# A change to a kernel

A Trainium2 kernel in Tile for eight cores. Each change is traced through the code before it is run; then its result is given, and at the end why.

## The inputs

From the reference program:

~~~python
D_MODEL = 1024
BATCH = 1
SEQ = 1024
DEPTH = 1
N_ATTN_HEADS = 8
HEAD_DIM = 64
ATTN_WIDTH = N_ATTN_HEADS * HEAD_DIM
N_CONV_GROUPS = 8
CONV_GROUP_DIM = 64
CONV_WIDTH = N_CONV_GROUPS * CONV_GROUP_DIM
CONV_KSIZE = 3
D_FF = 2816
Q_BLOCK = 128
N_SUBLAYERS = 3
N_MOD = 3
EPS = 1e-6
FFN_RES_WEIGHT = 0.5
MIX_IN_WIDTH = 3 * CONV_WIDTH + 3 * ATTN_WIDTH + 2 * D_MODEL
kernel_name = "hybrid_shortconv_stickbreaking_macaron_block"
_drawn_inputs = setup_float32
def setup_float32(seed: int = 0) -> dict:
    key = jax.random.key(0)
    ks = jax.random.split(key, 24)
    f32 = jnp.float32
    L, D = DEPTH, D_MODEL
    def nrm(k, shape, s):
        return jax.random.normal(k, shape, f32) * s
    return {
        "x": nrm(ks[0], (BATCH, SEQ, D), 1.0),
        "c": nrm(ks[1], (BATCH, D), 1.0),
        "w_ada": nrm(ks[2], (L, D, N_SUBLAYERS * N_MOD * D), 0.5 * D ** -0.5),
        "b_ada": nrm(ks[3], (L, N_SUBLAYERS * N_MOD * D), 0.02),
        "norm1_g": 1.0 + nrm(ks[4], (L, D), 0.02),
        "ffn1_w_gu": nrm(ks[5], (L, D, 2 * D_FF), D ** -0.5),
        "ffn1_w_down": nrm(ks[6], (L, D_FF, D), D_FF ** -0.5),
        "norm2_g": 1.0 + nrm(ks[7], (L, D), 0.02),
        "w_mix_in": nrm(ks[8], (L, D, MIX_IN_WIDTH), D ** -0.5),
        "b_merge": nrm(ks[9], (L, 2, D), 0.02),
        "conv_w": nrm(ks[10], (L, CONV_KSIZE, CONV_WIDTH), CONV_KSIZE ** -0.5),
        "w_conv_out": nrm(ks[11], (L, CONV_WIDTH, D), CONV_WIDTH ** -0.5),
        "w_attn_out": nrm(ks[12], (L, ATTN_WIDTH, D), ATTN_WIDTH ** -0.5),
        "w_out": nrm(ks[13], (L, D, D), D ** -0.5),
        "norm3_g": 1.0 + nrm(ks[14], (L, D), 0.02),
        "ffn2_w_gu": nrm(ks[15], (L, D, 2 * D_FF), D ** -0.5),
        "ffn2_w_down": nrm(ks[16], (L, D_FF, D), D_FF ** -0.5),
        "final_g": 1.0 + nrm(ks[17], (D,), 0.02),
    }
def setup_float32(seed=0):
    import zlib
    import numpy as np
    out = dict(_drawn_inputs(seed))
    spreads = {}
    factors = {'norm1_g': 8.0,
     'norm2_g': 7.217,
     'b_merge': 8.0,
     'norm3_g': 64.0,
     'final_g': 8.093,
     'w_attn_out': 3.04}
    for name, (base, spread) in spreads.items():
        noise = np.random.default_rng([zlib.crc32(name.encode()), seed]).standard_normal(out[name].shape)
        drawn = base * np.exp(spread * noise) if base else spread * noise
        out[name] = __import__('jax').numpy.asarray(drawn.astype(out[name].dtype))
    for name, factor in factors.items():
        out[name] = (out[name] * factor).astype(out[name].dtype)
    return out
def setup_inputs():
    return {k: jnp.asarray(v).astype(jnp.bfloat16) for k, v in setup_float32(0).items()}
~~~

## The kernel

This version passes the check below. Lines that stand in the diff are not repeated here, as marked.

~~~python
import concourse.bass as bass
import concourse.tile as tile
from concourse import mybir
BF = mybir.dt.bfloat16
F32 = mybir.dt.float32
ALU = mybir.AluOpType
AF = mybir.ActivationFunctionType
AX = mybir.AxisListType
GROUPS = [list(range(8))]
ALL = ("core_a", "core_b", "hbm")
P = 128
H = 64
EPS = 1e-6
HS = 2816 // 8
HT = ((0, 128), (128, 128), (256, 96))
NEG = -1.0e30
def input_shard_spec():
    return {
        "x": (None, ALL, None),
        "c": (None, ALL),
        "w_ada": (None, ALL, None),
        "ffn1_w_down": (None, ALL, None),
        "ffn2_w_down": (None, ALL, None),
    }
def kernel(tc, ins, outs):
    nc = tc.nc
    pid = nc.sync.partition_id()
    pidv = nc.vector.partition_id()
    paced = []
    def load(out, in_, depth=0, eng=None):
        i = (eng or nc.sync).dma_start(out=out, in_=in_)
        if depth:
            if len(paced) >= depth:
                tc.add_manual_dep(i.ins, paced[-depth].ins.name,
                                  mybir.DependencyInfo(mybir.DependencyClass.Sync, mybir.DependencyReason.DATA),
                                  reason="pace weight loads")
            paced.append(i)
        return i
    with (
        tc.sbuf_pool(name="wp", bufs=1) as wp,
        tc.sbuf_pool(name="ap", bufs=1) as ap,
# ... lines 42 to 47 stand in the diff
        def b2(name):
            return pa.tile([P, 1024], F32, name=name, tag="b2")
        craw = ap.tile([P, 1], BF, name="craw")
        load(craw[:], ins["c"][0, :].rearrange("(p o) -> p o", o=1))
        xr = ap.tile([P, 1024], BF, name="xr", tag="t0")
        load(xr[:], ins["x"][0, :, :])
        wada = wp.tile([P, 9216], BF, name="wada", tag="Wg")
        load(wada[:, 0:2048], ins["w_ada"][0, :, 0:2048])
        vec = ap.tile([P, P], BF, name="vec")
        load(vec[0:72, :], ins["b_ada"][0, :].rearrange("(j p) -> j p", p=P))
        for i, nm in enumerate(("norm1_g", "norm2_g", "norm3_g")):
            load(vec[72 + 8 * i:80 + 8 * i, :], ins[nm][0, :].rearrange("(j p) -> j p", p=P))
        load(vec[96:112, :], ins["b_merge"][0, :, :].rearrange("t (j p) -> (t j) p", p=P), eng=nc.gpsimd)
        load(vec[112:124, :], ins["conv_w"][0, :, :].rearrange("t (j p) -> (t j) p", p=P), eng=nc.gpsimd)
        fgr = ap.tile([8, P], BF, name="fgr")
        load(fgr[:], ins["final_g"][:].rearrange("(j p) -> j p", p=P), eng=nc.gpsimd)
        def load_gu(nm, tag, depth=0):
            w = wp.tile([P, 8, 2, HS], BF, name=nm + "_s", tag=tag)
            src = ins[nm][0, :, :].rearrange("(k p) (g n) -> p k g n", p=P, g=2)
            for k in range(8):
                load(w[:, k, :, :], src[:, k, :, bass.ds(pid * HS, HS)], depth)
            return w
        def load_dn(nm, tag, depth=0):
            w = wp.tile([P, 3, 1024], BF, name=nm + "_s", tag=tag)
            src = ins[nm][0, :, :]
            for t in range(2):
                load(w[:, t, :], src[t * P:(t + 1) * P, :], depth)
            load(w[0:96, 2, :], src[256:352, :], depth)
            return w
        D = 3
        wgu1 = load_gu("ffn1_w_gu", "wgu1")
        wd1 = load_dn("ffn1_w_down", "wd1", D)
        for i in range(2048, 9216, 1024):
            load(wada[:, i:i + 1024], ins["w_ada"][0, :, i:i + 1024], D)
        ident = ap.tile([P, P], BF, name="ident")
        nc.gpsimd.memset(ident[:], 0.0)
        nc.gpsimd.affine_select(out=ident[:], in_=ident[:], pattern=[[-1, P]], compare_op=ALU.not_equal,
                                fill=1.0, base=0, channel_multiplier=1)
        nhalf = ap.tile([P, 1], F32, name="nhalf")
        nc.vector.memset(nhalf[:], -0.5)
        epst = ap.tile([P, 1], F32, name="epst")
        nc.vector.memset(epst[:], EPS)
        ones = ap.tile([P, P], BF, name="ones")
        nc.vector.memset(ones[:], 1.0)
        neg1 = ap.tile([P, P], BF, name="neg1")
# ... lines 93 to 107 stand in the diff
            ps = b1("psada" + tag)
            for j in range(lo, hi):
                nc.tensor.matmul(ps[:, 2 * (j - lo):2 * (j - lo) + 2], lhsT=wada[:, j * P:(j + 1) * P], rhs=chl[:],
                                 start=True, stop=True)
            mine = ap.tile([P, n], F32, name="mine" + tag)
            nc.vector.tensor_reduce(mine[:], ps[:, 0:2 * n].rearrange("p (n t) -> p n t", t=2), AX.X, ALU.add)
            every = ap.tile([P, 8, n], F32, name="every" + tag)
            with tc.collective(replica_groups=GROUPS, shared_outs=[every[:]], sems=1, stream="ada" + tag) as cc:
# ... lines 116 to 122 stand in the diff
            gs = ap.tile([P, 8], F32, name="gs%d" % i)
            nc.vector.scalar_tensor_tensor(gs[:], in0=mod[:, 24 * i + 8:24 * i + 16], scalar=1.0,
                                           in1=vecT[:, 72 + 8 * i:80 + 8 * i], op0=ALU.add, op1=ALU.mult)
            return gs
        def gate_half(i):
# ... lines 128 to 135 stand in the diff
        ms = ap.tile([P, 1], F32, name="ms")
# ... lines 137 to 144 stand in the diff
            nc.tensor.transpose(pst[:, d * P:(d + 1) * P], xn[:, d * P:(d + 1) * P], ident[:])
        xnf = xnT[:].rearrange("p a b -> p (a b)")
        nc.vector.tensor_copy(xnf[:, 0:512], pst[:, 0:512])
        nc.scalar.copy(xnf[:, 512:1024], pst[:, 512:1024])
        xT = ap.tile([P, 8, P], BF, name="xT")
        pst2 = b1("pst2", [P, 1024], BF)
# ... lines 151 to 156 stand in the diff
                incs = []
                for i in range(chunks):
                    s = slice(i * m, (i + 1) * m)
                    incs.append(cc.remote_dma_broadcast_einops(
                        dst[:, n, s, :, :], src[:, s, n * H:(n + 1) * H], remote_sem=cc.sems[i],
                        repeat="R p k f -> S p k R f"))
                for i in range(chunks):
                    cc.wait_inc(cc.sems[i], incs[i], acquire=[dst[:, n, i * m:(i + 1) * m, :, :]])
# ... lines 165 to 171 stand in the diff
        scr = ap.tile([P, 1], F32, name="scr")
        def table(func, after):
            nc.scalar.activation(scr[0:after.shape[0], :], after, func, scale=0.0, bias=epst[0:after.shape[0], :])
        def rows(n):
# ... lines 176 to 188 stand in the diff
        def down(hT, wd, recv, n, name):
            with tc.collective(replica_groups=GROUPS, shared_outs=[recv[:, n, :, :, :]], sems=8, stream=name) as cc:
                incs = []
                for d in range(8):
                    pd = b1("pd")
                    for t, (h0, hn) in enumerate(HT):
                        nc.tensor.matmul(pd[:], lhsT=wd[0:hn, t, d * P:(d + 1) * P], rhs=hT[0:hn, t, n, :],
                                         start=t == 0, stop=t == 2)
                    part = sp.tile([P, 8, H], BF, name="part", tag="part", bufs=8)
                    pf = part[:].rearrange("p a b -> p (a b)")
                    nc.scalar.copy(pf, pd[:])
                    incs.append(cc.remote_dma_broadcast_einops(
# ... lines 201 to 216 stand in the diff
            nc.vector.tensor_tensor(t[:], h[:, :, rs], cols(gs[:], 8, f), ALU.mult)
            return t
        def inverse_rms(sq, inv, rs, after=None):
            f = rs.stop - rs.start
            pss = b1("pss")
            for d in range(8):
                nc.tensor.matmul(pss[:, 0:f], lhsT=ones[:], rhs=sq[:, d, :], start=d == 0, stop=d == 7)
            rt = sp.tile([P, H], F32, name="rt", tag="rt", bufs=2)
            nc.scalar.activation(rt[:, 0:f], pss[:, 0:f], AF.Sqrt, scale=1.0 / 1024, bias=epst[:])
            if after is not None:
                table(after, rt[:, 0:1])
            nc.vector.reciprocal(inv[:, rs], rt[:, 0:f])
        def modulated(n, t, inv, i, u, m=4):
            for c in range(0, 8, m):
                w = sp.tile([P, m, H], F32, name="mw", tag="ccs", bufs=2)
                nc.vector.tensor_tensor(w[:], t[:, c:c + m, :], inv[:, rows(n)].unsqueeze(1).broadcast_to([P, m, H]), ALU.mult)
                nc.vector.tensor_tensor(u[:, c:c + m, rows(n)], w[:], cols(mod[:, 24 * i + c:24 * i + c + m], m, H), ALU.add)
        h1 = ap.tile([P, 8, P], F32, name="h1", tag="hA")
        u2 = ap.tile([P, 8, P], BF, name="u2", tag="umod")
# ... lines 236 to 257 stand in the diff
            load(wcv[:, k, :], wmi[:, k, 0:1536], D)
        wqk = wp.tile([P, 8, 1024], BF, name="wqk", tag="Wqkv_a")
        for k in range(8):
            load(wqk[:, k, :], wmi[:, k, 1536:2560], D)
        wv = wp.tile([P, 8, 512], BF, name="wv", tag="Wqkv_b")
        for k in range(0, 8, 2):
            load(wv[:, k:k + 2, :], wmi[:, k:k + 2, 2560:3072], D)
        wgt = wp.tile([P, 8, 2048], BF, name="wgt", tag="Wg")
        for g in range(2):
            for k in range(8):
                load(wgt[:, k, g * 1024:(g + 1) * 1024], wmi[:, k, 3072 + g * 1024:4096 + g * 1024], D)
        woo = ap.tile([P, 2, 4, 1024], BF, name="woo", tag="A2")
        wco, wao = woo[:, 0, :, :], woo[:, 1, :, :]
        for w, nm in ((wco, "w_conv_out"), (wao, "w_attn_out")):
            src = ins[nm][0, :, :].rearrange("(k p) n -> p k n", p=P)
            for k in range(4):
                load(w[:, k, :], src[:, k, :], D)
        wout = [wp.tile([P, 4, 1024], BF, name="wout0", tag="wgu1"), wp.tile([P, 4, 1024], BF, name="wout1", tag="wd1")]
        src = ins["w_out"][0, :, :].rearrange("(k p) n -> p k n", p=P)
        for k in range(8):
# ... lines 278 to 336 stand in the diff
        vs = ap.tile([P, 8, 64], BF, name="vs")
        nc.vector.tensor_copy(vs[:].rearrange("p a b -> p (a b)"), pv[:])
        qt = ap.tile([P, 8, P], BF, name="qt", tag="t0")
        kt = ap.tile([P, 8, P], BF, name="kt", tag="t1")
        vh = ap.tile([P, 8, 64], BF, name="vh")
        with tc.collective(replica_groups=GROUPS, shared_outs=[qt[:], kt[:], vh[:]], sems=3, stream="qkv") as cc:
            incs = []
            for i, (dst, src) in enumerate(((kt, qks[:, 1, :, :, :]), (qt, qks[:, 0, :, :, :]), (vh, vs[:]))):
                s = src.rearrange("p c t f -> p (c t) f") if i < 2 else src
# ... lines 346 to 353 stand in the diff
        vv = ap.tile([P, 8, 2, 64], BF, name="vv")
        for i in range(2):
            nc.vector.tensor_copy(vv[:, :, i, :], vh[:])
        def banks(lo):
            return [(a, b) for a, b in ((lo, 512), (max(lo, 512), 1024)) if a < b]
        def segs(lo):
            return [(lo, lo + P)] + banks(lo + P)
# ... lines 361 to 373 stand in the diff
            for a, b in segs(lo):
                diag = a == lo
                nc.tensor.matmul(ps[:, a:b], lhsT=kz[:, lo:lo + P], rhs=qf[:, a:b], start=True, stop=not diag)
                if diag:
                    nc.tensor.matmul(ps[:, a:b], lhsT=ident[:], rhs=maskn[:], start=False, stop=True)
            spf = sp.tile([P, 1024], F32, name="spf", tag="spf", bufs=2)
            nc.scalar.activation(spf[:, lo:1024], ps[:, lo:1024], AF.Softplus, scale=0.125)
            nc.vector.scalar_tensor_tensor(dt(j, lo, 1024), in0=ps[:, lo:1024], scalar=0.125, in1=spf[:, lo:1024],
                                           op0=ALU.mult, op1=ALU.subtract)
            nc.gpsimd.tensor_copy(spt(j, lo, 1024), spf[:, lo:1024])
            if j > 0:
# ... lines 385 to 404 stand in the diff
                nc.tensor.matmul(ps[:, a:b], lhsT=ident[:], rhs=dt(j, a, b), start=True, stop=False)
                if a > lo:
                    nc.tensor.matmul(ps[:, a:b], lhsT=neg1[:], rhs=sall(j, a, b), start=False, stop=False)
# ... lines 408 to 429 stand in the diff
            t0 = sp.tile([P, P], F32, name="cv", tag="ccs", bufs=2)
            nc.vector.tensor_scalar(t0[:], vc[:, a, 0:P], vecT[:, 112 + a:113 + a], None, ALU.mult)
            for i in range(1, 3):
                nc.vector.scalar_tensor_tensor(t0[:], in0=vc[:, a, i:P + i], scalar=vecT[:, 112 + 4 * i + a:113 + 4 * i + a],
                                               in1=t0[:], op0=ALU.mult, op1=ALU.add)
            nc.vector.tensor_tensor(yc[:, a, :], cbs[:, a, :], t0[:], ALU.mult)
        def outproj(w, y, n, d0, name):
            ps = b1(name, [P, 4, H])
            for d in range(4):
                for k in range(4):
                    nc.tensor.matmul(ps[:, d, :], lhsT=w[:, k, (d0 + d) * P:(d0 + d + 1) * P], rhs=y[:, k, rows(n)],
                                     start=k == 0, stop=k == 3)
            return ps
# ... lines 443 to 451 stand in the diff
        u3a = wp.tile([P, 2, 8, 8, H], BF, name="u3a", tag="Wconv")
        mg = ap.tile([P, 8, P], BF, name="mg", tag="t1")
# ... lines 454 to 486 stand in the diff
        inv4 = ap.tile([P, P], F32, name="inv4")
        oT = ap.tile([P, 8, P], BF, name="oT", tag="t2")
        oall = [wp.tile([H, 8, 1024], BF, name="oall0", tag="Wg"), wp.tile([32, 8, 1024], BF, name="oall1", tag="Wconv"),
                wp.tile([32, 8, 1024], BF, name="oall2", tag="Wqkv_a")]
        outv = outs[0][0, :, :].rearrange("(r p) d -> p r d", p=P)
# ... lines 492 to 507 stand in the diff
            with tc.collective(replica_groups=GROUPS, shared_outs=[rv], sems=4, stream=name) as cc:
                incs = []
                for c in range(4):
                    pd = b1("pd")
                    for e in range(2):
                        d = 2 * c + e
                        for t, (h0, hn) in enumerate(HT):
                            nc.tensor.matmul(pd[:, e * 256:(e + 1) * 256], lhsT=wd2[0:hn, t, d * P:(d + 1) * P],
                                             rhs=hT2[0:hn, t, 1, :].rearrange("p (r f) -> p r f", f=H)[:, :, q * 32:(q + 1) * 32],
                                             start=t == 0, stop=t == 2)
                    part = sp.tile([P, 8, 2, 32], BF, name="part", tag="part", bufs=8)
                    nc.scalar.copy(part[:], pd[:].rearrange("p (e r f) -> p r e f", e=2, r=8))
                    incs.append(cc.remote_dma_broadcast_einops(
                        rv[:, c, :, :, :], part[:], remote_sem=cc.sems[c], rearrange="R p S e f -> S p R e f"))
                    between(c)
                for c in range(4):
                    cc.wait_inc(cc.sems[c], incs[c], acquire=[rv[:, c, :, :, :]])
            return rv
        def reduce4(q, rv, c, sq):
            ys = b1("ys", [P, 2, 32])
            rs = slice(H + q * 32, H + (q + 1) * 32)
            for r in range(8):
                nc.tensor.matmul(ys[:].rearrange("p a b -> p (a b)"), lhsT=ident[:], rhs=rv[:, c, r, :, :].rearrange("p e f -> p (e f)"),
                                 start=r == 0, stop=r == 7)
            for e in range(2):
                d = 2 * c + e
# ... lines 534 to 549 stand in the diff
        rb = down4(1, "d21b", lambda c: reduce4(0, ra, c, sq4[0]))
        for q, rv in ((0, ra), (1, rb)):
            rs = slice(H + q * 32, H + (q + 1) * 32)
            if q:
                for c in range(4):
# ... lines 555 to 558 stand in the diff
~~~

## The check

Each version is built for the chip and then run in the instruction-level simulator with its race detector on. The run must end, and the outputs must be finite and agree with the reference within bounds. A version can fail by a data race, a semaphore race, a deadlock, NaN or inf, wrong values, a read of memory that it has not written, or a refusal by the build. The simulator fills memory that was never written with NaN and refuses most reads of bytes that still belong to an earlier tile. Tile gives a tile its slot at its first write; tiles of one tag take their slots in the order in which the code first writes them, while other ready work may be reordered; a deadlock over slots is found when the kernel is built. The race detector takes semaphore waits and drains, with what follows from them, as order. Queue order serves between TensorE's matmuls and transposes, except in the row-tile case below; on another engine it does not order a compute instruction's write after an earlier compute instruction's read, whatever the distance. It also counts as data races, when nothing orders them, two engines on one PSUM bank and 32-partition quadrant, reads included; two matmuls from different row tiles of one tiling mode into one bank and quadrant; and two Pool instructions in which different Q7 cores both read or both write the same 16 partitions, the cores being counted from each operand's start partition. A wait on an engine's compute instruction covers its earlier compute instructions. Most reads of SBUF or PSUM bytes last written under another tensor's name are refused, padding included.

## Change 1, to the kernel above

~~~diff
--- before.py
+++ after.py
@@ -42,6 +42,7 @@
         tc.sbuf_pool(name="sp", bufs=3) as sp,
         tc.psum_pool(name="pb", bufs=4) as pb,
         tc.psum_pool(name="pa", bufs=2) as pa,
+        tc.manual_schedule(engines={mybir.EngineType.PE, mybir.EngineType.Activation, mybir.EngineType.DVE}),
     ):
         def b1(name, shape=None, dt=F32):
             return pb.tile(shape or [P, 512], dt, name=name, tag="b1")
@@ -93,15 +94,26 @@
         nc.vector.memset(neg1[:], -1.0)
         zer = ap.tile([P, P], BF, name="zer")
         nc.vector.memset(zer[:], 0.0)
+        hsel = ap.tile([P, 2], F32, name="hsel")
+        nc.vector.memset(hsel[:], 0.0)
+        nc.vector.memset(hsel[0:64, 0:1], 1.0)
+        nc.vector.memset(hsel[64:128, 1:2], 1.0)
+        hmask = ap.tile([P, 1], F32, name="hmask")
+        nc.vector.tensor_copy(hmask[:], hsel[:, bass.ds(pidv % 2, 1)])
+        halo = ap.tile([P, 9, 8], F32, name="halo")
+        nc.vector.memset(halo[:, 0, :], 0.0)
+        tri = ap.tile([P, P], BF, name="tri")
+        nc.gpsimd.affine_select(out=tri[:], in_=neg1[:], pattern=[[-1, P]], compare_op=ALU.is_gt,
+                                fill=0.0, base=0, channel_multiplier=1)
+        maskn = ap.tile([P, P], BF, name="maskn")
+        nc.gpsimd.affine_select(out=maskn[:], in_=zer[:], pattern=[[1, P]], compare_op=ALU.is_gt,
+                                fill=NEG, base=0, channel_multiplier=-1)
         cact = ap.tile([P, 1], F32, name="cact")
         nc.scalar.activation(cact[:], craw[:], AF.Silu)
         chl = ap.tile([P, 2], BF, name="chl")
         nc.vector.tensor_copy(chl[:, 0:1], cact[:])
         nc.vector.tensor_tensor(chl[:, 1:2], cact[:], chl[:, 0:1], ALU.subtract)
-        psv = b1("psv", [P, P], BF)
-        nc.tensor.transpose(psv[:, 0:124], vec[0:124, :], ident[0:124, 0:124])
         vecT = ap.tile([P, 124], F32, name="vecT")
-        nc.vector.tensor_copy(vecT[:], psv[:, 0:124])
         mod = ap.tile([P, 72], F32, name="mod")
         def ada(lo, hi, tag):
             n = hi - lo
@@ -116,7 +128,9 @@
                 (recv,) = cc.sems
                 inc = cc.remote_dma_broadcast_einops(every[:], mine[:], remote_sem=recv, repeat="R p f -> S p R f")
                 cc.wait_inc(recv, inc, acquire=[every[:]])
-            red = ap.tile([P, n], F32, name="red" + tag)
+            return lo, hi, every
+        def ada_sum(lo, hi, every):
+            red = ap.tile([P, hi - lo], F32, name="red%d" % lo)
             nc.vector.tensor_reduce(red[:], every[:].rearrange("p r f -> p f r"), AX.X, ALU.add)
             nc.vector.tensor_tensor(mod[:, lo:hi], red[:], vecT[:, lo:hi], ALU.add)
         def gscale(i):
@@ -128,8 +142,6 @@
             gh = ap.tile([P, 8], F32, name="gh%d" % i)
             nc.vector.tensor_scalar(gh[:], mod[:, 24 * i + 16:24 * i + 24], 0.5, None, ALU.mult)
             return gh
-        ada(0, 16, "a")
-        gs1 = gscale(0)
         junk = sp.tile([P, 1024], BF, name="junk", tag="w2", bufs=2)
         ssq = ap.tile([P, 1], F32, name="ssq")
         nc.scalar.activation(junk[:], xr[:], AF.Square, accum_out=ssq[:])
@@ -137,8 +149,12 @@
         nc.vector.tensor_scalar(ms[:], ssq[:], 1.0 / 1024, EPS, ALU.mult, ALU.add)
         inv1 = ap.tile([P, 1], F32, name="inv1")
         nc.gpsimd.tensor_tensor(inv1[:], ms[:], nhalf[:], ALU.pow)
+        ada_a = ada(0, 16, "a")
+        psv = b1("psv", [P, P], BF)
+        nc.tensor.transpose(psv[:, 0:124], vec[0:124, :], ident[0:124, 0:124])
         xn = ap.tile([P, 1024], BF, name="xn", tag="t1")
         nc.vector.tensor_scalar(xn[:], xr[:], inv1[:, 0:1], None, ALU.mult)
+        nc.vector.tensor_copy(vecT[:], psv[:, 0:124])
         xnT = ap.tile([P, 8, P], BF, name="xnT", tag="t2")
         pst = b1("pst", [P, 1024], BF)
         for d in range(8):
@@ -151,6 +167,12 @@
         for d in range(8):
             nc.tensor.transpose(pst2[:, d * P:(d + 1) * P], xr[:, d * P:(d + 1) * P], ident[:])
         nc.scalar.copy(xT[:].rearrange("p a b -> p (a b)"), pst2[:])
+        psf = b1("psf", [P, 8], BF)
+        nc.tensor.transpose(psf[:], fgr[:], ident[0:8, 0:8])
+        ada_sum(*ada_a)
+        gs1 = gscale(0)
+        fgT = ap.tile([P, 8], F32, name="fgT")
+        nc.vector.tensor_copy(fgT[:], psf[:])
         def gather(src, dst, n, chunks, name):
             m = 8 // chunks
             with tc.collective(replica_groups=GROUPS, shared_outs=[dst[:, n, :, :, :]], sems=chunks, stream=name) as cc:
@@ -165,7 +187,7 @@
         xna = ap.tile([P, 2, 8, 8, H], BF, name="xna", tag="A2")
         for n in range(2):
             gather(xnT, xna, n, 4, "xg%d" % n)
-        for n in range(2):
+        def mod1(n):
             for k in range(8):
                 v = xna[:, n, k, :, :].rearrange("p r f -> p (r f)")
                 nc.vector.tensor_scalar(v, v, gs1[:, k:k + 1], mod[:, k:k + 1], ALU.mult, ALU.add)
@@ -176,13 +198,15 @@
             return slice(n * H, (n + 1) * H)
         def cols(v, m, f):
             return v.unsqueeze(2).broadcast_to([P, m, f])
-        def gate_up(u, wgu, hT, n, t):
+        def gate_up(u, wgu, hT, n, t, hook=None):
             h0, hn = HT[t]
             pg, pu = b1("pg"), b1("pu")
             for g, ps in ((0, pg), (1, pu)):
                 for k in range(8):
                     nc.tensor.matmul(ps[0:hn, :], lhsT=wgu[:, k, g, h0:h0 + hn],
                                      rhs=u[:, n, k, :, :].rearrange("p r f -> p (r f)"), start=k == 0, stop=k == 7)
+                if g == 0 and hook is not None:
+                    hook()
             sg = sp.tile([P, 512], F32, name="sg", tag="spf", bufs=2)
             nc.scalar.activation(sg[0:hn, :], pg[0:hn, :], AF.Silu)
             nc.vector.tensor_tensor(hT[0:hn, t, n, :], pu[0:hn, :], sg[0:hn, :], ALU.mult)
@@ -201,16 +225,16 @@
                         recv[:, n, d, :, :], part[:], remote_sem=cc.sems[d], rearrange="R p S f -> S p R f"))
                 for d in range(8):
                     cc.wait_inc(cc.sems[d], incs[d], acquire=[recv[:, n, d, :, :]])
-        def residual(n, recv, h, hprev, gh):
-            sq = sp.tile([P, 8, H], BF, name="sq", tag="sq", bufs=2)
-            for d in range(8):
+        def residual(n, recv, h, hprev, gh, sq, ds):
+            for d in ds:
                 ysum = sp.tile([P, H], F32, name="ysum", tag="ysum", bufs=2)
                 nc.vector.tensor_reduce(ysum[:], recv[:, n, d, :, :].rearrange("p r f -> p f r"), AX.X, ALU.add)
                 nc.vector.scalar_tensor_tensor(h[:, d, rows(n)], in0=ysum[:], scalar=gh[:, d:d + 1],
                                                in1=hprev[:, d, rows(n)], op0=ALU.mult, op1=ALU.add)
                 if d % 2:
                     nc.scalar.activation(sq[:, d - 1:d + 1, :], h[:, d - 1:d + 1, rows(n)], AF.Square)
-            return sq
+        def new_sq():
+            return sp.tile([P, 8, H], BF, name="sq", tag="sq", bufs=2)
         def scaled(h, gs, rs):
             f = rs.stop - rs.start
             t = sp.tile([P, 8, f], F32, name="hn", tag="w2", bufs=2)
@@ -236,22 +260,26 @@
         inv2 = ap.tile([P, P], F32, name="inv2")
         hT1 = ap.tile([P, 3, 2, 512], BF, name="hT1", tag="hT")
         recv1 = ap.tile([P, 2, 8, 8, H], BF, name="recv1", tag="A4")
-        for t in range(3):
+        mod1(0)
+        for t in range(2):
             gate_up(xna, wgu1, hT1, 0, t)
-        ada(16, 72, "b")
+        mod1(1)
+        gate_up(xna, wgu1, hT1, 0, 2)
+        ada_b = ada(16, 72, "b")
+        down(hT1, wd1, recv1, 0, "d10")
+        gate_up(xna, wgu1, hT1, 1, 0)
+        ada_sum(*ada_b)
         gh1, gh2, gh3 = gate_half(0), gate_half(1), gate_half(2)
         gs2, gs3 = gscale(1), gscale(2)
-        down(hT1, wd1, recv1, 0, "d10")
-        sq = residual(0, recv1, h1, xT, gh1)
-        gate_up(xna, wgu1, hT1, 1, 0)
+        sq = new_sq()
+        residual(0, recv1, h1, xT, gh1, sq, range(0, 4))
+        gate_up(xna, wgu1, hT1, 1, 1)
+        residual(0, recv1, h1, xT, gh1, sq, range(4, 8))
         hs = scaled(h1, gs2, rows(0))
-        inverse_rms(sq, inv2, rows(0), AF.Silu)
+        gate_up(xna, wgu1, hT1, 1, 2)
+        inverse_rms(sq, inv2, rows(0))
         modulated(0, hs, inv2, 1, u2)
-        gate_up(xna, wgu1, hT1, 1, 1)
-        gate_up(xna, wgu1, hT1, 1, 2)
-        table(AF.Sqrt, hT1[0:96, 2, 1, 0:1])
         down(hT1, wd1, recv1, 1, "d11")
-        sq = residual(1, recv1, h1, xT, gh1)
         wmi = ins["w_mix_in"][0, :, :].rearrange("(k p) n -> p k n", p=P)
         wcv = wp.tile([P, 8, 1536], BF, name="wcv", tag="Wconv")
         for k in range(8):
@@ -278,59 +306,62 @@
             load(wout[k // 4][:, k % 4, :], src[:, k, :], D)
         wgu2 = load_gu("ffn2_w_gu", "Wqkv_a", D)
         wd2 = load_dn("ffn2_w_down", "Wqkv_b", D)
-        tri = ap.tile([P, P], BF, name="tri")
-        nc.gpsimd.affine_select(out=tri[:], in_=neg1[:], pattern=[[-1, P]], compare_op=ALU.is_gt,
-                                fill=0.0, base=0, channel_multiplier=1)
-        maskn = ap.tile([P, P], BF, name="maskn")
-        nc.gpsimd.affine_select(out=maskn[:], in_=zer[:], pattern=[[1, P]], compare_op=ALU.is_gt,
-                                fill=NEG, base=0, channel_multiplier=-1)
-        psf = b1("psf", [P, 8], BF)
-        nc.tensor.transpose(psf[:], fgr[:], ident[0:8, 0:8])
-        fgT = ap.tile([P, 8], F32, name="fgT")
-        nc.vector.tensor_copy(fgT[:], psf[:])
-        hsel = ap.tile([P, 2], F32, name="hsel")
-        nc.vector.memset(hsel[:], 0.0)
-        nc.vector.memset(hsel[0:64, 0:1], 1.0)
-        nc.vector.memset(hsel[64:128, 1:2], 1.0)
-        hmask = ap.tile([P, 1], F32, name="hmask")
-        nc.vector.tensor_copy(hmask[:], hsel[:, bass.ds(pidv % 2, 1)])
-        def mixin(ps, w, c0, cnt, n, bias=None):
-            for c in range(cnt):
-                if bias is not None:
-                    nc.tensor.matmul(ps[:, c, :], lhsT=vec[0:124, :],
-                                     rhs=ident[0:124, bias + c:bias + c + 1].broadcast_to([124, H]), start=True, stop=False)
-                for k in range(8):
-                    nc.tensor.matmul(ps[:, c, :], lhsT=w[:, k, c0 + c * P:c0 + (c + 1) * P],
-                                     rhs=u2[:, k, rows(n)], start=bias is None and k == 0, stop=k == 7)
-            return ps
+        def column(ps, w, c0, c, n, bias=None):
+            if bias is not None:
+                nc.tensor.matmul(ps[:, c, :], lhsT=vec[0:124, :],
+                                 rhs=ident[0:124, bias + c:bias + c + 1].broadcast_to([124, H]), start=True, stop=False)
+            for k in range(8):
+                nc.tensor.matmul(ps[:, c, :], lhsT=w[:, k, c0 + c * P:c0 + (c + 1) * P],
+                                 rhs=u2[:, k, rows(n)], start=bias is None and k == 0, stop=k == 7)
         vc = ap.tile([P, 4, P + 2], F32, name="vc")
         cbs = ap.tile([P, 4, P], F32, name="cbs")
         def conv_in(n):
-            pcc = mixin(b1("pcc", [P, 8, H]), wcv, 512, 8, n)
+            pcc = b1("pcc", [P, 8, H])
+            for c in range(8):
+                column(pcc, wcv, 512, c, n)
             ccs = sp.tile([P, 4, H], F32, name="ccs", tag="ccs", bufs=2)
             nc.scalar.copy(ccs[:], pcc[:, 0:4, :])
-            nc.vector.tensor_tensor(vc[:, :, 2 + n * H:2 + (n + 1) * H], pcc[:, 4:8, :], ccs[:], ALU.mult)
-            pcb = mixin(b1("pcb", [P, 4, H]), wcv, 0, 4, n)
+            pcb = b1("pcb", [P, 4, H])
+            for c in range(4):
+                column(pcb, wcv, 0, c, n)
             nc.scalar.copy(cbs[:, :, rows(n)], pcb[:])
+            return lambda: nc.vector.tensor_tensor(vc[:, :, 2 + n * H:2 + (n + 1) * H], pcc[:, 4:8, :], ccs[:], ALU.mult)
         th = ap.tile([P, 16, P], F32, name="th")
-        def gates(n):
-            pgt = b2("pgt").rearrange("p (c f) -> p c f", f=H)
+        def gate_steps(n):
             for g in range(2):
-                mixin(pgt[:, g * 8:(g + 1) * 8, :], wgt, g * 1024, 8, n, bias=96 + 8 * g)
-            return nc.scalar.activation(th[:, :, rows(n)], pgt, AF.Tanh, scale=0.5)
+                pgt = b1("pgt", [P, 8, H])
+                for c in range(8):
+                    column(pgt, wgt, g * 1024, c, n, bias=96 + 8 * g)
+                    if c == 7:
+                        nc.scalar.copy(th[:, 8 * g:8 * g + 8, rows(n)], pgt[:])
+                    yield
+        def gate_tanh(n):
+            nc.scalar.activation(th[:, :, rows(n)], th[:, :, rows(n)], AF.Tanh, scale=0.5)
         qks = ap.tile([P, 2, 4, 2, P], BF, name="qks", tag="hB")
         def qk_in(n):
-            pqk = mixin(b1("pqk", [P, 8, H]), wqk, 0, 8, n)
+            pqk = b1("pqk", [P, 8, H])
             v = pqk[:].rearrange("p (g c) f -> p g c f", g=2)
-            nc.scalar.copy(qks[:, :, :, 0, rows(n)], v)
-            nc.vector.tensor_copy(qks[:, :, :, 1, rows(n)], v)
-        conv_in(0)
-        qk_in(0)
+            for g in (1, 0):
+                for c in range(4):
+                    column(pqk, wqk, 0, 4 * g + c, n)
+                yield
+            for t in range(2):
+                nc.scalar.copy(qks[:, 1, :, t, rows(n)], v[:, 1, :, :])
+                nc.vector.tensor_copy(qks[:, 0, :, t, rows(n)], v[:, 0, :, :])
+            yield
+        vc0 = conv_in(0)
+        qk0 = qk_in(0)
+        next(qk0)
+        sq = new_sq()
+        residual(1, recv1, h1, xT, gh1, sq, range(8))
         hs = scaled(h1, gs2, rows(1))
-        inverse_rms(sq, inv2, rows(1), AF.Tanh)
+        vc0()
+        inverse_rms(sq, inv2, rows(1), AF.Softplus)
+        next(qk0)
         modulated(1, hs, inv2, 1, u2)
-        gates(0)
-        qk_in(1)
+        next(qk0)
+        for _ in qk_in(1):
+            pass
         pv = b1("pv")
         for k in range(8):
             nc.tensor.matmul(pv[:], lhsT=u2[:, k, :], rhs=wv[:, k, :], start=k == 0, stop=k == 7)
@@ -346,8 +377,13 @@
                 incs.append(cc.remote_dma_broadcast_einops(dst[:], s, remote_sem=cc.sems[i], rearrange="R p S f -> S p R f"))
             for i, dst in enumerate((kt, qt, vh)):
                 cc.wait_inc(cc.sems[i], incs[i], acquire=[dst[:]])
-        gates(1)
-        table(AF.Softplus, th[:, 0, H:H + 1])
+        conv_in(1)()
+        hal = ap.tile([P, 4, 2], F32, name="hal")
+        nc.vector.tensor_copy(hal[:], vc[:, :, P:P + 2])
+        with tc.collective(replica_groups=GROUPS, shared_outs=[halo[:, 1:9, :]], sems=1, stream="halo") as cc:
+            i0 = cc.remote_dma_broadcast_einops(halo[:, 1:9, :], hal[:].rearrange("p a b -> p (a b)"),
+                                                remote_sem=cc.sems[0], repeat="R p f -> S p R f")
+            cc.wait_inc(cc.sems[0], i0, acquire=[halo[:, 1:9, :]])
         qf = qt[:].rearrange("p r f -> p (r f)")
         kz = ap.tile([P, 1024], BF, name="kz", tag="t2")
         nc.vector.tensor_scalar(kz[:], kt[:].rearrange("p r f -> p (r f)"), hmask[:, 0:1], None, ALU.mult)
@@ -361,13 +397,14 @@
         tris = ap.tile([P, 8192], BF, name="tris", tag="A4")
         spo = [sum(1024 - i * P for i in range(j)) - j * P for j in range(8)]
         sao = [4608 + sum(896 - i * P for i in range(j)) - (j + 1) * P for j in range(7)]
-        att = wp.tile([P, 4608 + 4 * 1024], BF, name="att", tag="Wg")
+        att = wp.tile([P, 4608 + 4 * 1024], BF, name="att", tag="Wconv")
         def spt(j, a, b):
             return tris[:, spo[j] + a:spo[j] + b]
         def sall(j, a, b):
             return tris[:, sao[j] + a:sao[j] + b]
         def dt(j, a, b):
             return att[:, spo[j] + a:spo[j] + b]
+        fill = (x for n in range(2) for x in gate_steps(n))
         for j in range(7, -1, -1):
             lo = j * P
             ps = b2("pz")
@@ -385,20 +422,15 @@
                 nc.vector.tensor_copy(sall(j - 1, lo, lo + P), spt(j, lo, lo + P))
                 if j < 7:
                     nc.vector.tensor_tensor(sall(j - 1, lo + P, 1024), sall(j, lo + P, 1024), spt(j, lo + P, 1024), ALU.add)
+            for _ in range((0, 1, 2, 3, 4, 4, 5, 5)[7 - j]):
+                next(fill, None)
         table(AF.Exp, spf[:, 0:1])
-        conv_in(1)
-        hal = ap.tile([P, 4, 2], F32, name="hal")
-        nc.vector.tensor_copy(hal[:], vc[:, :, P:P + 2])
-        halo = ap.tile([P, 9, 8], F32, name="halo")
-        nc.vector.memset(halo[:, 0, :], 0.0)
-        with tc.collective(replica_groups=GROUPS, shared_outs=[halo[:, 1:9, :]], sems=1, stream="halo") as cc:
-            i0 = cc.remote_dma_broadcast_einops(halo[:, 1:9, :], hal[:].rearrange("p a b -> p (a b)"),
-                                                remote_sem=cc.sems[0], repeat="R p f -> S p R f")
-            cc.wait_inc(cc.sems[0], i0, acquire=[halo[:, 1:9, :]])
+        for _ in fill:
+            pass
         po = [b1("po0"), b1("po1")]
         for n in range(2):
             nc.tensor.matmul(po[n][:], lhsT=zer[:], rhs=qf[:, n * 512:(n + 1) * 512], start=True, stop=False)
-        for j in range(7, -1, -1):
+        def exponent(j):
             lo = j * P
             ps = b2("pe")
             for a, b in segs(lo):
@@ -408,22 +440,19 @@
                 nc.tensor.matmul(ps[:, a:b], lhsT=tri[:], rhs=spt(j, a, b), start=False, stop=True)
             at = att[:, 4608 + (j % 4) * 1024:5632 + (j % 4) * 1024]
             nc.scalar.activation(at[:, lo:1024], ps[:, lo:1024], AF.Exp)
-            for a, b in banks(lo):
+            return at
+        def weighted(j, at):
+            for a, b in banks(j * P):
                 n = a // 512
                 nc.tensor.matmul(po[n][:, a - n * 512:b - n * 512], lhsT=vv[:, j, :, :].rearrange("p a b -> p (a b)"),
                                  rhs=at[:, a:b], start=False, stop=j == 0)
-        os_ = ap.tile([P, 8, P], BF, name="os_", tag="t2")
-        of = os_[:].rearrange("p a b -> p (a b)")
-        nc.scalar.copy(of[:, 0:512], po[0][:])
-        nc.vector.tensor_copy(of[:, 512:1024], po[1][:])
-        og = ap.tile([P, 8, P], BF, name="og", tag="t0")
-        with tc.collective(replica_groups=GROUPS, shared_outs=[og[:]], sems=1, stream="og") as cc:
-            i0 = cc.remote_dma_broadcast_einops(og[:], os_[:], remote_sem=cc.sems[0], rearrange="R p S f -> S p R f")
-            cc.wait_inc(cc.sems[0], i0, acquire=[og[:]])
-        og2 = ap.tile([P, 4, P], BF, name="og2")
-        ogv = og[:].rearrange("p (a t) f -> p a t f", t=2)
-        nc.vector.tensor_copy(og2[0:64, :, :], ogv[0:64, :, 0, :])
-        nc.vector.tensor_copy(og2[64:128, :, :], ogv[64:128, :, 1, :])
+        at = exponent(7)
+        for j in range(6, -1, -1):
+            nxt = exponent(j)
+            if j in (5, 3):
+                gate_tanh((5 - j) // 2)
+            weighted(j + 1, at)
+            at = nxt
         nc.vector.tensor_copy(vc[:, :, 0:2], halo[:, bass.ds(pidv, 1), :].rearrange("p o (a b) -> p (o a) b", a=4))
         yc = ap.tile([P, 4, P], BF, name="yc")
         for a in range(4):
@@ -443,9 +472,24 @@
         def gated(g, d0, ps, n):
             t = th[:, 8 * g + d0:8 * g + d0 + 4, rows(n)]
             nc.vector.scalar_tensor_tensor(t, in0=t, scalar=1.0, in1=ps[:], op0=ALU.add, op1=ALU.mult)
-        for n in range(2):
+        def conv_out(n):
             for d0 in (0, 4):
                 gated(0, d0, outproj(wco, yc, n, d0, "pya"), n)
+        weighted(0, at)
+        os_ = ap.tile([P, 8, P], BF, name="os_", tag="t2")
+        of = os_[:].rearrange("p a b -> p (a b)")
+        nc.scalar.copy(of[:, 0:512], po[0][:])
+        nc.vector.tensor_copy(of[:, 512:1024], po[1][:])
+        og = ap.tile([P, 8, P], BF, name="og", tag="t0")
+        with tc.collective(replica_groups=GROUPS, shared_outs=[og[:]], sems=1, stream="og") as cc:
+            i0 = cc.remote_dma_broadcast_einops(og[:], os_[:], remote_sem=cc.sems[0], rearrange="R p S f -> S p R f")
+            cc.wait_inc(cc.sems[0], i0, acquire=[og[:]])
+        og2 = ap.tile([P, 4, P], BF, name="og2")
+        ogv = og[:].rearrange("p (a t) f -> p a t f", t=2)
+        conv_out(0)
+        nc.vector.tensor_copy(og2[0:64, :, :], ogv[0:64, :, 0, :])
+        nc.vector.tensor_copy(og2[64:128, :, :], ogv[64:128, :, 1, :])
+        conv_out(1)
         h2 = ap.tile([P, 8, P], F32, name="h2", tag="hB")
         inv3 = ap.tile([P, P], F32, name="inv3")
         u3 = ap.tile([P, 8, P], BF, name="u3", tag="t0")
@@ -454,33 +498,35 @@
         def merged(n, d0):
             gated(1, d0, outproj(wao, og2, n, d0, "pyb"), n)
             nc.vector.tensor_tensor(mg[:, d0:d0 + 4, rows(n)], th[:, d0:d0 + 4, rows(n)], th[:, 8 + d0:12 + d0, rows(n)], ALU.add)
-        def mixed(n, d0, sq):
+        hs = [sp.tile([P, 8, H], F32, name="hn", tag="w2", bufs=2) for n in range(2)]
+        sqs = [new_sq() for n in range(2)]
+        def mixed(n, d0):
             pw = b1("pw", [P, 4, H])
             for d in range(d0, d0 + 4):
                 for k in range(8):
                     nc.tensor.matmul(pw[:, d - d0, :], lhsT=wout[k // 4][:, k % 4, d * P:(d + 1) * P],
                                      rhs=mg[:, k, rows(n)], start=k == 0, stop=k == 7)
-            w = sp.tile([P, 4, H], F32, name="rw", tag="ccs", bufs=2)
-            nc.vector.tensor_tensor(w[:], pw[:], cols(gh2[:, d0:d0 + 4], 4, H), ALU.mult)
-            nc.vector.tensor_tensor(h2[:, d0:d0 + 4, rows(n)], w[:], h1[:, d0:d0 + 4, rows(n)], ALU.add)
-            nc.scalar.activation(sq[:, d0:d0 + 4, :], h2[:, d0:d0 + 4, rows(n)], AF.Square)
+            def rest():
+                w = sp.tile([P, 4, H], F32, name="rw", tag="ccs", bufs=2)
+                hd = h2[:, d0:d0 + 4, rows(n)]
+                nc.vector.tensor_tensor(w[:], pw[:], cols(gh2[:, d0:d0 + 4], 4, H), ALU.mult)
+                nc.vector.tensor_tensor(hd, w[:], h1[:, d0:d0 + 4, rows(n)], ALU.add)
+                nc.scalar.activation(sqs[n][:, d0:d0 + 4, :], hd, AF.Square)
+                nc.vector.tensor_tensor(hs[n][:, d0:d0 + 4, :], hd, cols(gs3[:, d0:d0 + 4], 4, H), ALU.mult)
+            return rest
         for n in range(2):
             for d0 in (0, 4):
                 merged(n, d0)
         table(AF.Sqrt, mg[:, 0, 0:1])
-        sqs = [sp.tile([P, 8, H], BF, name="sq", tag="sq", bufs=2) for n in range(2)]
-        mixed(0, 0, sqs[0])
-        mixed(0, 4, sqs[0])
-        hs = scaled(h2, gs3, rows(0))
-        mixed(1, 0, sqs[1])
+        mixed(0, 0)()
+        mixed(0, 4)()
+        r0 = mixed(1, 0)
         inverse_rms(sqs[0], inv3, rows(0))
-        modulated(0, hs, inv3, 2, u3)
+        r1 = mixed(1, 4)
+        modulated(0, hs[0], inv3, 2, u3)
         gather(u3, u3a, 0, 4, "ug0")
-        mixed(1, 4, sqs[1])
-        hs = scaled(h2, gs3, rows(1))
-        inverse_rms(sqs[1], inv3, rows(1), AF.Silu)
-        modulated(1, hs, inv3, 2, u3)
-        gather(u3, u3a, 1, 4, "ug1")
+        r0()
+        r1()
         hT2 = ap.tile([P, 3, 2, 512], BF, name="hT2", tag="hT")
         recv2 = ap.tile([P, 2, 8, 8, H], BF, name="recv2", tag="A4")
         h3 = ap.tile([P, 8, P], F32, name="h3", tag="hA")
@@ -492,16 +538,18 @@
         def write_out(i, hf, rs):
             f = rs.stop - rs.start
             nc.vector.tensor_tensor(oT[:, :, rs], hf[:], inv4[:, rs].unsqueeze(1).broadcast_to([P, 8, f]), ALU.mult)
-            pt = b1("pt", [P, 1024], BF)
-            for d in range(8):
-                nc.tensor.transpose(pt[0:f, d * P:(d + 1) * P], oT[:, d, rs], ident[:])
-            orow = sp.tile([H, 1024], BF, name="orow", tag="w2", bufs=2)
-            nc.vector.tensor_copy(orow[0:f, 0:512], pt[0:f, 0:512])
-            nc.scalar.copy(orow[0:f, 512:1024], pt[0:f, 512:1024])
-            with tc.collective(replica_groups=GROUPS, shared_outs=[oall[i][:]], sems=1, stream="out%d" % i) as cc:
-                i0 = cc.remote_dma_broadcast_einops(oall[i][:], orow[0:f, :], remote_sem=cc.sems[0], repeat="R p f -> S p R f")
-                cc.wait_inc(cc.sems[0], i0, acquire=[oall[i][:]])
-            nc.sync.dma_start(out=outv[rs], in_=oall[i][:])
+            def send():
+                pt = b1("pt", [P, 1024], BF)
+                for d in range(8):
+                    nc.tensor.transpose(pt[0:f, d * P:(d + 1) * P], oT[:, d, rs], ident[:])
+                orow = sp.tile([H, 1024], BF, name="orow", tag="w2", bufs=2)
+                nc.vector.tensor_copy(orow[0:f, 0:512], pt[0:f, 0:512])
+                nc.scalar.copy(orow[0:f, 512:1024], pt[0:f, 512:1024])
+                with tc.collective(replica_groups=GROUPS, shared_outs=[oall[i][:]], sems=1, stream="out%d" % i) as cc:
+                    i0 = cc.remote_dma_broadcast_einops(oall[i][:], orow[0:f, :], remote_sem=cc.sems[0], repeat="R p f -> S p R f")
+                    cc.wait_inc(cc.sems[0], i0, acquire=[oall[i][:]])
+                nc.sync.dma_start(out=outv[rs], in_=oall[i][:])
+            return send
         def down4(q, name, between):
             rv = recv2[:, 1, :, :, :].rearrange("p d r f -> p (d r f)")[:, q * 2048:(q + 1) * 2048]
             rv = rv.rearrange("p (c r e f) -> p c r e f", c=4, r=8, e=2)
@@ -534,16 +582,23 @@
                 nc.vector.scalar_tensor_tensor(h3[:, d, rs], in0=ys[:, e, :], scalar=gh3[:, d:d + 1],
                                                in1=h2[:, d, rs], op0=ALU.mult, op1=ALU.add)
             nc.scalar.activation(sq[:, 2 * c:2 * c + 2, :], h3[:, 2 * c:2 * c + 2, rs], AF.Square)
-        for t in range(3):
-            gate_up(u3a, wgu2, hT2, 0, t)
+        def norm3_rest():
+            inverse_rms(sqs[1], inv3, rows(1), AF.Silu)
+            modulated(1, hs[1], inv3, 2, u3)
+            gather(u3, u3a, 1, 4, "ug1")
+        gate_up(u3a, wgu2, hT2, 0, 0, norm3_rest)
+        gate_up(u3a, wgu2, hT2, 0, 1)
+        gate_up(u3a, wgu2, hT2, 0, 2)
         down(hT2, wd2, recv2, 0, "d20")
-        sq = residual(0, recv2, h3, h2, gh3)
+        sq = new_sq()
+        residual(0, recv2, h3, h2, gh3, sq, range(0, 4))
         gate_up(u3a, wgu2, hT2, 1, 0)
+        residual(0, recv2, h3, h2, gh3, sq, range(4, 8))
         hf = scaled(h3, fgT, rows(0))
+        gate_up(u3a, wgu2, hT2, 1, 1)
         inverse_rms(sq, inv4, rows(0), AF.Silu)
-        gate_up(u3a, wgu2, hT2, 1, 1)
-        write_out(0, hf, rows(0))
-        gate_up(u3a, wgu2, hT2, 1, 2)
+        emit0 = write_out(0, hf, rows(0))
+        gate_up(u3a, wgu2, hT2, 1, 2, emit0)
         table(AF.Sqrt, hT2[0:96, 2, 1, 0:1])
         sq4 = [sp.tile([P, 8, 32], BF, name="sq4", tag="sq", bufs=2) for q in range(2)]
         ra = down4(0, "d21a", lambda c: None)
@@ -555,4 +610,4 @@
                     reduce4(1, rb, c, sq4[1])
             hf = scaled(h3, fgT, rs)
             inverse_rms(sq4[q], inv4, rs)
-            write_out(1 + q, hf, rs)
+            write_out(1 + q, hf, rs)()
~~~

### Trace

1. Hunks in order.
   - `tc.manual_schedule` over PE, Activation and DVE.
   - `hsel`, `hmask`, `tri`, `maskn` and the `halo` memset move to the start.
   - `ada` is split into a send and `ada_sum`; `psv`, `psf` and `fgT` move.
   - The `xna` modulation becomes `mod1(n)`; `gate_up` gains a `hook`.
   - `residual` takes `sq` and a range; FFN1 is reordered.
   - `mixin` becomes `column`; `conv_in` returns a deferred DVE multiply; `gate_steps` (tag b1) and `qk_in` become generators.
   - The halo exchange moves before attention; `att` moves from tag Wg to Wconv.
   - `weighted` trails `exponent` by one trip; `mixed` returns `rest`.
   - Norm 3 for rows 1 and the first output send become hooks.

2. Early constants. `tri` reads `neg1` and `maskn` reads `zer`; both memsets stand above. `hmask` reads all of `hsel`: zeroed, then rows 0 to 63 column 0 and rows 64 to 127 column 1. The affine selects start at partition 0, so each Q7 core stays on its own 16 partitions. `halo[:, 0, :]` is zeroed, and slots 1 to 8 come from the exchange. Who writes `halo[:, pidv, :]` before its read? Index 0 is the memset; indices 1 to 7 are ranks 0 to 6, acquired through `acquire=[halo[:, 1:9, :]]`.

3. `ada`. `ada(0, 16)` returns `lo, hi, every`; `mine` keeps `n`; `red` takes `hi - lo`. `ada_sum` reads `vecT`, whose copy from `psv` now follows `xn` and precedes `ada_sum(*ada_a)`. `gs1` is made after that and used in `mod1`, called later still. For the second call, columns 16 to 71 are summed before `gate_half` and before `gscale(1)`. Nothing reads `mod` beyond 15 sooner. Names `red0` and `red16` differ.

4. FFN1 order. `mod1(0)` precedes `gate_up(..., 0, 0)`, and `mod1(1)` precedes `gate_up(..., 1, 0)`. `residual(0)` runs d 0..3 and then 4..7: squares come at d=1 for 0:2, d=3 for 2:4, d=5 for 4:6, d=7 for 6:8. `scaled` and `inverse_rms` follow both halves. `down(..., 1)` follows all three row-1 gates.

5. Deferred reads around `vc0`. b1 first writes: `pcc`, `pcb`, `pqk`, then `pss`: four slots, and `vc0()` stands before `pss` in the code. Could in-order DVE block PE there? `residual` on DVE waits only for `recv1`, whose sends come from the earlier `down`; `vc0` waits for finished matmuls. The `ccs` slot stays held until `vc0`, before `modulated(1)` takes `mw` tiles. No cycle.

6. `qk_in`. First `next`: columns 4..7; second: 0..3; third: copies. Each column's start clears bank bits but keeps data, as the Trainium skill's PSUM page states, and no column is open when the next starts. ACT writes `qks[:, 1, :, t]` and DVE `qks[:, 0, :, t]`, t = 0, 1: all four blocks are filled. Both read one bank; the accesses share one tile, and same-bank accesses of two engines within a tensor are serialised. `for _ in qk_in(1)` exhausts its generator.

7. Gates. Yields: 2 × 2 × 8 = 32. The loop draws 0+1+2+3+4+4+5+5 = 24, and the drain takes the remaining 8. Bias rows are 96 + 8g + c, at most 111, inside `vec[0:124]`. At c=7 the bank is copied to `th[:, 8g:8g+8, rows(n)]`; g=0 and 1 cover all 16. `gate_tanh(0)` is at j=5 and `gate_tanh(1)` at j=3, both before `conv_out`. `pgt` takes one b1 slot at a time and is gone by the second `po` bank's need: two `po` plus any `pgt` remain within four.

8. Tag Wconv: `wcv` 24576 bytes, `att` 8704 × 2 = 17408, `u3a` 16384, then `oall1`. `conv_in(1)` is the last reader of `wcv` and precedes the first `dt` write at j=7. The last `att` reader is `weighted(0, at)`, before the `ug0` gather into `u3a`. Tag Wg: `wada`, `wgt` 32768, `oall0`; `wgt` is drained long before `emit0`. Neither tag grows.

9. The loads for `wgu2` (tag Wqkv_a) stand above the `wqk` reads. Does a wait loop arise? The blocked loads are on the sync queue, outside the manual set; pacing makes a load depend on earlier loads only, and `qk_in` needs only `wqk`, loaded before. `att` left Wg, and no load waits for it. No cycle in the printed lines.

10. Attention pipeline. `exponent(7)`, `exponent(6)`, `weighted(7)`, …, `exponent(0)`, `weighted(1)`, then `weighted(0)`. b2 holds at most two `pe`. The `at` slot is j % 4: j=3 reuses slot 3 after `weighted(7)`. For j=7, `banks(896)` is (896, 1024), inside `at[:, 896:1024]` just written. `stop` falls at j=0, before `os_` copies. `os_` (t2) follows the last `kz` read; `og` (t0) follows the last `qf` read.

11. Halo and conv. `hal` reads columns 128:130 of `vc`; `conv_in(1)()` writes 66:130. `vc[:, :, 0:2]` is written before the taps. `yc` is complete before `conv_out(0)`; `og2` before `merged`.

12. `mixed`. The closure reads kernel variable `hs`, the list; later code binds `hf`, never `hs`, so `hs[1]` in `norm3_rest` is right. b1 order: two `pw` released, `pw`(1,0) held, `pss`, `pw`(1,4): within four. `r0` and `r1` write `sqs[1]` and `hs[1]` before the hook reads them. Tag w2 gets `hs[0]`, `hs[1]`, `hf`, `orow` in write order over two slots, and each predecessor is read earlier in code. `h2` rows 1 are complete before `reduce4`.

13. Hooks. In `gate_up`, `pg` is written, the hook writes `pss` or `pt`, then `pu`: three slots. The hook's PE work needs `sqs[1]` or `oT`, neither dependent on `pu`, so the in-order PE does not wait on itself. `norm3_rest` fills `u3a[:, 1]` before `gate_up(u3a, ..., 1, 0)`. The final `write_out(1 + q, hf, rs)()` calls `send`.

14. Left out: internals of the collective. The riskiest new access is the first `att` write over `wcv` in Wconv, closed by `conv_in(1)()` standing before the pz loop; next is the in-order PE against the hooks, closed by step 13. No printed line yields a failure; the forecast is a pass.

Verdict before the run: it passes the check (chance of passing: 77 in 100).

### Result

The version passed the check.

## Why change 1 passed

A near version deadlocked:

~~~text
concourse.bass_interp.DeadlockException: Deadlock detected!
Tile og_1673 (needed by I-1675, InstRemoteDMABroadcastHostgenTriggerAnt from kernel.py::484) is waiting for a slot of tag 't0' of pool 'ap' (bufs=1); all of that tag's slots are held by qt_1064.
Tile att_1191 (needed by I-1197, InstTensorScalarPtr from kernel.py::418) is waiting for a slot of tag 'Wg' of pool 'wp' (bufs=1); all of that tag's slots are held by wgt_710.
Tile pz_1220 (needed by I-1221, InstMatmult from kernel.py::413) is waiting for a slot of tag 'b2' of pool 'pa' (bufs=2); all of that tag's slots are held by pz_1192, pz_1200.
[cut]
~~~

From that version to this one:

~~~diff
--- before.py
+++ after.py
@@ -398,5 +398,5 @@
         spo = [sum(1024 - i * P for i in range(j)) - j * P for j in range(8)]
         sao = [4608 + sum(896 - i * P for i in range(j)) - (j + 1) * P for j in range(7)]
-        att = wp.tile([P, 4608 + 4 * 1024], BF, name="att", tag="Wg")
+        att = wp.tile([P, 4608 + 4 * 1024], BF, name="att", tag="Wconv")
         def spt(j, a, b):
             return tris[:, spo[j] + a:spo[j] + b]
~~~

The place most likely to break is the slot that `att` takes while the gate columns are still being fed to the PE. `gate_steps` reads `wgt` (tag Wg) through `column`, and the pz loop now draws 24 of its 32 steps, with the last 8 after the loop. The printed line that keeps it right is `tag="Wconv"` on `att`: the last reader of `wcv` there is `conv_in(1)()`, which stands above the loop, so `dt` at j=7 can get its slot.

The near version kept `att` on Wg. Its message ties up the cycle: att_1191 waits for wgt_710, and pz_1220 waits for pz_1192 and pz_1200 (likely j=5 behind j=7 and j=6). The `dt` write, likely I-1197, cannot read and release the first pz. The PE, held to code order by `manual_schedule`, stops at the third pz with 31 gate columns behind it, so `wgt` is never released. The og/qt line looks like a consequence.

In the old kernel `gates(1)` stood before the loop, so Wg was safe there. `conv_in(1)`, a reader of `wcv`, stood after it, but that kernel had no `manual_schedule`, so the printed lines do not settle whether Wconv would have deadlocked there. The rule that decides is slot release at the last reader with first writes in code order, on a PE held to code order by `manual_schedule`; it comes from the check's text, the message and the printed code.

On a chip. No chip run of this version is shown, and a pass in the simulator leaves that open.

The trace in hindsight. The forecast was right. Step 8 decided it: it names `conv_in(1)` as the last reader of `wcv`, before the first `dt` write, and step 14 ranks that access first. Step 7 gives the counts that matter, 32 yields with 24 drawn in the loop and 8 after. Step 9 notes that `att` left Wg but does not follow the cycle that staying would have closed; the near version's message supplies it. Step 2 is wrong in one detail: `hmask` reads one column of `hsel`, chosen by `pidv % 2`, not all of it; the order it argues still holds. The pass settles the doubt of step 14 about the collective's internals in the simulator only.

To carry over. When a change spreads one tile's readers through a later loop on an engine kept in code order, check that no tile first written inside that loop shares the `bufs=1` tag of the tile still being read while its later reads stand behind work that needs the new tile; one cure is to move it to a tag whose last reader stands above the loop.
